# A change to a kernel

A Trainium2 kernel in raw Bass. Each change is traced through the code before it is run; then its result is given, and at the end why.

## The inputs

From the reference program:

~~~python
D_MODEL = 1024
BATCH = 1
SEQ = 256
DEPTH = 2
N_MEM = 256
MLA_HEADS = 4
MLA_Q_RANK = 256
MLA_KV_RANK = 128
MLA_NOPE_DIM = 64
MLA_ROPE_DIM = 32
MLA_V_DIM = 64
FOX_HEADS = 6
FOX_HEAD_DIM = 64
FOX_GATE_BIAS_MEAN = 3.0
DIL_HEADS = 6
DIL_HEAD_DIM = 64
DILATED_PAIRS = ((128, 1), (512, 4), (2048, 16))
D_MIX = MLA_HEADS * MLA_V_DIM + FOX_HEADS * FOX_HEAD_DIM + DIL_HEADS * DIL_HEAD_DIM
IN_SPLITS = (MLA_Q_RANK, MLA_KV_RANK, MLA_ROPE_DIM,
             3 * FOX_HEADS * FOX_HEAD_DIM, FOX_HEADS,
             3 * DIL_HEADS * DIL_HEAD_DIM)
IN_COLS = sum(IN_SPLITS)
XATTN_HEADS = 4
N_EXPERTS = 16
N_GROUPS = 4
EXPERTS_PER_GROUP = N_EXPERTS // N_GROUPS
TOP_K = 2
D_EXPERT = 256
ROPE_THETA = 10000.0
Q_BLOCK = 128
DIL_BLOCK = 64
NORM_EPS = 1e-5
NEG_INF = -1e30
DEEPNORM_ALPHA = (2 * DEPTH) ** 0.25
DEEPNORM_BETA = (8 * DEPTH) ** -0.25
kernel_name = "hybrid_mla_fox_dilated_moe_deepnorm"
~~~

The reference program's inputs, by name, type and shape:

~~~text
x: float32 [1, 256, 1024]
mem: float32 [1, 256, 1024]
positions: int32 [1, 256]
w_in: float32 [2, 1024, 2726]
b_forget: float32 [2, 6]
mla_q_gain: float32 [2, 256]
mla_kv_gain: float32 [2, 128]
mla_w_uq: float32 [2, 256, 384]
mla_w_ukv: float32 [2, 128, 512]
w_mix_out: float32 [2, 1024, 1024]
ln_mix_g: float32 [2, 1024]
ln_mix_b: float32 [2, 1024]
xattn_w_q: float32 [2, 1024, 1024]
xattn_w_kv: float32 [2, 1024, 2048]
xattn_w_o: float32 [2, 1024, 1024]
ln_mem_g: float32 [2, 1024]
ln_mem_b: float32 [2, 1024]
router_w: float32 [1024, 16]
router_bias: float32 [16]
expert_w_gate: float32 [2, 16, 1024, 256]
expert_w_up: float32 [2, 16, 1024, 256]
expert_w_down: float32 [2, 16, 256, 1024]
ln_ffn_g: float32 [2, 1024]
ln_ffn_b: float32 [2, 1024]
~~~

## The kernel

This version passes the check below. Parts that the changes do not touch are left out, as marked.

~~~python
from contextlib import ExitStack
import numpy as np
import concourse.bass as bass
from concourse import mybir
F32 = mybir.dt.float32
F32R = mybir.dt.float32r
I32 = mybir.dt.int32
ALU = mybir.AluOpType
ACT = mybir.ActivationFunctionType
AX = mybir.AxisListType.X
P = 128
MLA_H, FOX_H, DIL_H, X_H = 4, 6, 6, 4
HD = 64
ROPE = 32
MLA_D, FOX_D, DIL_D = 96, 66, 64
QR, KVR = 256, 128
NE, NG, EPG, DE = 16, 4, 4, 256
# ... lines 18 to 21 left out
RAW = 12
SPL = 4
TURNED, VALUED = 3, 4
class Signal:
    def __init__(self, sem, per, ahead=0):
        self.sem, self.per, self.ahead = sem, per, ahead
    def at(self, layer, count):
        return layer * self.per + (self.ahead + count)
# ... lines 30 to 49 left out
def build(nc, x, mem, positions, w_in, b_forget, mla_q_gain, mla_kv_gain, mla_w_uq, mla_w_ukv, w_mix_out,
          ln_mix_g, ln_mix_b, xattn_w_q, xattn_w_kv, xattn_w_o, ln_mem_g, ln_mem_b, router_w, router_bias,
          expert_w_gate, expert_w_up, expert_w_down, ln_ffn_g, ln_ffn_b, out):
    _, T, DM = x.shape
    L = w_in.shape[0]
    TT = T // P
    KC = DM // P
    assert TT == 2 and KC == 8 and mem.shape[1] == T
    ALPHA = float((2 * L) ** 0.25)
    HEADS = MLA_H + FOX_H + DIL_H
# ... lines 60 to 69 left out
    index = {key: i for i, key in enumerate(stream)}
# ... lines 71 to 86 left out
    def lo_at(i):
        return RAW + i + 1
    def out_of_ring(i):
        return stream[i][1] == "MH0" or stream[i][1:] in (("U0", 0), ("U0", 1))
# ... lines 91 to 97 stand in the diff
    used_at = {i: n for n, i in enumerate(sorted(range(len(stream)), key=when_used))}
    def free_at(i):
        return SPL + used_at[i] + 1
    ring = [i for i in range(len(stream)) if not out_of_ring(i)]
    turn_of = {i: n for n, i in enumerate(ring)}
# ... lines 103 to 107 left out
    with ExitStack() as ctx:
        base = -(-nc.sbuf_base // 64) * 64
        place = [base]
        def sb(name, shape, dt=F32, at=None):
            size = int(np.prod(shape[1:])) * 4
            size = -(-size // 64) * 64
            if at is None:
                at = place[0]
                place[0] += size
            return nc.alloc_sbuf_tensor_at(name, shape, dt, offset=at), at + size
        raw, _ = sb("raw", [P, RAW, 1024])
        w_split, _ = sb("w_split", [P, 2, SPL, 1024], F32R)
        w_hi, w_lo = w_split[:, 0, :, :], w_split[:, 1, :, :]
        xs, _ = sb("xs", [P, TT, DM])
        xT_at = place[0]
        xT_hi, _ = sb("xT_hi", [P, KC, T], F32R)
        xT_lo, _ = sb("xT_lo", [P, KC, T], F32R)
        memT_hi, _ = sb("memT_hi", [P, KC, T], F32R)
        memT_lo, _ = sb("memT_lo", [P, KC, T], F32R)
        gb, _ = sb("gb", [P, 2, DM])
        ident, _ = sb("ident", [P, P])
# ... lines 129 to 132 left out
        ones, _ = sb("ones", [P, P], F32R)
# ... lines 134 to 141 left out
        st, _ = sb("st", [P, 8, 4])
# ... lines 143 to 148 left out
        earlier, _ = sb("earlier", [P, EPG, EPG])
# ... lines 150 to 172 left out
        kv_work = place[0]
        kTx, _ = sb("kTx", [P, KC, T])
        vx, _ = sb("vx", [P, TT, DM])
        head_work = place[0]
# ... lines 177 to 185 left out
        scaled, e6 = sb("scaled", [P, TT, DM], at=head_work + 4 * DM)
# ... lines 187 to 200 left out
        assert m6 <= m3
        junk_end, n1 = sb("junk_end", [P, DM], at=work)
        scaled_end, n2 = sb("scaled_end", [P, TT, DM], at=n1)
        assert n2 <= m2
# ... lines 205 to 210 stand in the diff
        silu, m3a = sb("silu", [P, 2, DE], at=m2a)
        aT_hi, m4a = sb("aT_hi", [P, 2, 2, P], F32R, at=m3a)
        aT_lo, m5a = sb("aT_lo", [P, 2, 2, P], F32R, at=m4a)
        rt, m6a = sb("rt", [P, 16, TT * NE], at=m5a)
        assert m6a <= xT_end
        ov_up, o1 = sb("ov_up", [P, KC, 2 * DE], at=work)
# ... lines 217 to 236 left out
        bank = [ctx.enter_context(nc.psum_tensor(f"bank{i}", [P, 512], F32)) for i in range(8)]
# ... lines 238 to 240 left out
        def signal(name, per, ahead=0):
            return Signal(sem(name), per, ahead)
# ... lines 243 to 265 left out
        def job_done(l, name):
            if name in turning:
                return turned.sem, turned.at(l, turning.index(name) + 1)
            return split_free, free_at(index[l, name, last_of[name]])
        def banks(l, name):
            return [bank[2 * pair[l][name]], bank[2 * pair[l][name] + 1]]
        early_kept = signal("early_kept", 1)
        keys_moved = signal("keys_moved", 1, 1)
        raw_in = [sem(f"raw_in{i}") for i in range(RAW)]
        hi_ready = sem("hi_ready")
        lo_ready = sem("lo_ready")
        split_free = sem("split_free")
        turned = signal("turned", 7)
        job_a = signal("job_a", evac_a[0][-1])
        job_v = signal("job_v", evac_v[0][-1])
        x_ready = signal("x_ready", 6, 2)
        ln_nmean = signal("ln_nmean", 6)
# ... lines 283 to 287 left out
        x_half = signal("x_half", 1)
# ... lines 289 to 293 left out
        ln_scaled = signal("ln_scaled", 6)
# ... lines 295 to 308 left out
        o_done = signal("o_done", HEADS + X_H)
        o_hi = signal("o_hi", HEADS // 2 + X_H)
        o_lo = signal("o_lo", HEADS // 2 + X_H)
        rms_step = signal("rms_step", 2)
        fz_v = signal("fz_v", 2)
# ... lines 314 to 321 stand in the diff
        ranked = signal("ranked", 2)
        sel_ready = signal("sel_ready", TT)
        gs_done = signal("gs_done", 1)
        gs_ready = signal("gs_ready", 1)
        xg_done = signal("xg_done", KC)
        xg_a = signal("xg_a", KC)
# ... lines 328 to 340 left out
        ov_in = [sem(f"ov_in{l}") for l in range(L)]
# ... lines 342 to 369 left out
        feat = lambda w: w.rearrange("(k p) n -> p k n", p=P)
# ... lines 371 to 406 left out
        def _(sp):
            def tokens(t):
                sp.dma_start(xs[:, t, :], x[0][t * P:(t + 1) * P, :]).then_inc(x_in[t], 16)
            tokens(0)
            def load(i):
                sp.wait_ge(lo_ready, lo_at(i - RAW))
                for dst, src in pieces_of(i):
                    sp.dma_start(dst, src).then_inc(raw_in[i % RAW], 16)
            def pieces_of(i):
                l, name, j = stream[i]
                slot = i % RAW
# ... lines 418 to 433 left out
                if name in ("MH0", "MH1"):
                    c0 = 0 if name == "MH0" else 256
                    return [(row.rearrange("p (k n) -> p k n", k=4), feat(xattn_w_kv[l])[:, 4 * j:4 * j + 4, c0:c0 + 256])]
                src, c0 = {"MK0": (xattn_w_kv, 0), "MK1": (xattn_w_kv, 512), "ME1": (xattn_w_kv, 512), "MV0": (xattn_w_kv, 1024),
                           "MV1": (xattn_w_kv, 1536), "WO0": (w_mix_out, 0), "WO1": (w_mix_out, 512),
                           "XQ0": (xattn_w_q, 0), "XQ1": (xattn_w_q, 512), "XO0": (xattn_w_o, 0),
                           "XO1": (xattn_w_o, 512)}[name]
# ... lines 441 to 446 stand in the diff
                    sp.dma_start(pos_i[:, :], positions[0].rearrange("(t p) -> p t", p=P),
                                 allow_slow_non_contiguous=True).then_inc(pos_in, 16)
                    sp.dma_start(mem_tok[:, :, :], mem[0].rearrange("(t p) d -> p t d", p=P)).then_inc(mem_in, 16)
            sp.wait_ge(x_ready.sem, x_ready.at(L - 1, 5))
            sp.dma_start(out[0][0:P, :], xs[:, 0, :]).then_inc(out_sent, 16)
            sp.wait_ge(end_half.sem, end_half.at(L - 1, 1))
            sp.dma_start(out[0][P:2 * P, 0:DM // 2], xs[:, 1, 0:DM // 2]).then_inc(out_sent, 16)
            sp.wait_ge(x_ready.sem, x_ready.at(L - 1, 6))
            sp.dma_start(out[0][P:2 * P, DM // 2:DM], xs[:, 1, DM // 2:DM]).then_inc(out_sent, 16)
            sp.wait_ge(out_sent, 48)
# ... lines 457 to 462 left out
        def split_hi(act, i):
            w = width(i)
            act.wait_ge(raw_in[i % RAW], landed_value[i])
            if i in turn_of:
                act.wait_ge(split_free, slot_freed(i))
            nc.scalar.activation(halves_of(i)[0][:, 0:w], raw[:, i % RAW, 0:w], ACT.Copy).then_inc(hi_ready, 1)
        def split_lo(dve, i):
            w = width(i)
            dve.wait_ge(hi_ready, hi_at(i))
            hi, lo = halves_of(i)
            nc.vector.tensor_tensor(lo[:, 0:w], raw[:, i % RAW, 0:w], hi[:, 0:w].bitcast(F32), ALU.subtract).then_inc(lo_ready, 1)
# ... lines 474 to 478 left out
        def _(pool):
            nc.gpsimd.memset(ident[:, :], 0.0).then_inc(ident_in, 1)
# ... lines 481 to 498 left out
            nc.gpsimd.memset(nmean[:, :], -1.0 / DM).then_inc(const_pool, 1)
# ... lines 500 to 516 left out
                def step(ins):
                    ins.then_inc(const_pool, 1)
                    steps[0] += 1
                    pool.wait_ge(const_pool, steps[0])
# ... lines 521 to 536 left out
            def rotate(l, dst, src, n_heads, half, step, n0):
# ... lines 538 to 540 left out
                x1, x2 = src[:, :, :, 0:half], src[:, :, :, half:2 * half]
# ... lines 542 to 545 left out
                nc.gpsimd.tensor_tensor(t[0], x1, c_, ALU.mult).then_inc(rope_step.sem, 1)
                nc.gpsimd.tensor_tensor(t[1], x2, s_, ALU.mult).then_inc(rope_step.sem, 1)
                nc.gpsimd.tensor_tensor(t[2], x1, s_, ALU.mult).then_inc(rope_step.sem, 1)
                nc.gpsimd.tensor_tensor(t[3], x2, c_, ALU.mult).then_inc(rope_step.sem, 1)
                pool.wait_ge(rope_step.sem, rope_step.at(l, n0 + 4))
                nc.gpsimd.tensor_tensor(dst[:, :, :, 0:half], t[0], t[1], ALU.subtract).then_inc(rope_step.sem, 1)
                nc.gpsimd.tensor_tensor(dst[:, :, :, half:2 * half], t[2], t[3], ALU.add).then_inc(rope_step.sem, 1)
            def norm(l, n, g_dram, b_dram):
                pool.wait_ge(x_ready.sem, x_ready.at(l, 2 * n))
# ... lines 555 to 568 left out
            pool.wait_ge(raw_in[index[0, "FV", 1] % RAW], landed_value[index[0, "FV", 1]])
            pool.nop().then_inc(paused_p, 1)
            small(0)
            pool.dma_start(rbias[:, :], router_bias.rearrange("(a n) -> a n", a=1).to_broadcast([P, NE])).then_inc(bias_in, 16)
            pool.wait_ge(mem_in, 16)
            for l in range(L):
# ... lines 575 to 579 left out
                pool.wait_ge(job_a.sem, job_a.at(l, evac_a[l][job["A"]]))
                pool.nop().then_inc(paused_p, 1)
                sq = sm1[:, 0:2, :]
                nc.gpsimd.tensor_scalar(sq, sq, 1.0, EPS, ALU.mult, ALU.add).then_inc(rms_step.sem, 1)
# ... lines 584 to 590 left out
                pool.wait_ge(job_a.sem, job_a.at(l, evac_a[l][job["UQ"]]))
                rotate(l, mq[:, :, :, HD:HD + ROPE], mq[:, :, :, HD:HD + ROPE], MLA_H, 16, 2, 6)
                for t in range(TT):
                    nc.gpsimd.tensor_copy(mk[:, t, :, HD:HD + ROPE],
                                          kf[:, t, 0:ROPE].unsqueeze(1).to_broadcast([P, MLA_H, ROPE]))\
                        .then_inc(rope_step.sem, 1)
                if l == 0:
                    dilated_masks()
                for n, (name, q) in enumerate((("DQ", dq), ("DK", dk))):
                    pool.wait_ge(job_a.sem, job_a.at(l, evac_a[l][job[name]]))
# ... lines 601 to 606 stand in the diff
                with pool.If(over > 0):
                    pool.wait_ge(split_free, free_at(index[l, f"D{NE - 1}", 1]))
                    pool.nop().then_inc(paused_p, 1)
                    with pool.Fori(0, EPG) as e:
# ... lines 611 to 615 left out
                        pool.dma_start(ov_down[:, :, :], feat(expert_w_down[l].rearrange("(g e) k n -> g e k n", g=NG)[which][e])).then_inc(ov_in[l], 16)
        @block.scalar
        def _(act):
# ... lines 619 to 628 left out
            def wait_job(l, name):
                act.wait_ge(*job_done(l, name))
            def turn_x(l, name, t):
                wait_job(l, name)
                for h, b in enumerate(banks(l, name)):
                    nc.scalar.activation(xT_hi[:, 4 * h:4 * h + 4, t * P:(t + 1) * P],
                                         b[:, :].rearrange("p (k m) -> p k m", k=4), ACT.Copy).then_inc(job_a.sem, 1)
            def turn_later(l):
                for h, b in enumerate(banks(l, "XT1")):
# ... lines 638 to 641 left out
                    nc.scalar.activation(xT_hi[:, 4 * h:4 * h + 4, P:2 * P],
                                         b[:, :].rearrange("p (k m) -> p k m", k=4), ACT.Copy).then_inc(job_a.sem, 1)
            def keep_tokens(l, t):
                act.wait_ge(x_ready.sem, x_ready.at(l, TT + t + 1))
                nc.scalar.activation(xs_hi[:, t, :], xs[:, t, :], ACT.Copy).then_inc(xs_a.sem, 1)
            def copy_job(l, name, dst, w):
                wait_job(l, name)
                for t, b in enumerate(banks(l, name)):
                    nc.scalar.activation(dst(t), w(b), ACT.Copy).then_inc(job_a.sem, 1)
# ... lines 651 to 659 left out
            def evac_pT(l, h):
                act.wait_ge(pt_done.sem, pt_done.at(l, h + 1))
                act.wait_ge(o_done.sem, o_done.at(l, h - 1))
                nc.scalar.activation(turned_of(h), B_PT[:, 0:3 * P], ACT.Copy).then_inc(pT_ready.sem, 1)
            def exps(l, h):
# ... lines 665 to 668 left out
                for t in range(TT):
                    if h < HEADS:
                        act.wait_ge(s_masked.sem, s_masked.at(l, 2 * h + t + 1))
                        sl = slice(0, P) if t == 0 else slice(P, 3 * P)
                        src, scale = probs_of(h)[:, sl], -1.0
                    else:
                        sl = slice(t * T, (t + 1) * T)
                        src, scale = score_bank(h)[:, sl], 1.0 / 16.0
# ... lines 677 to 679 left out
            def evac_o(l, h):
                if h < HEADS:
                    n = h // 2
                    act.wait_ge(o_done.sem, o_done.at(l, h + 1))
# ... lines 684 to 739 left out
            for l in range(L):
# ... lines 741 to 752 left out
                for t, b in enumerate(banks(l, "A")):
                    for g, (c0, n) in enumerate(((0, QR), (QR, KVR))):
                        nc.scalar.activation(junk[:, t * 512 + c0:t * 512 + c0 + n], b[:, c0:c0 + n], ACT.Square,
                                             scale=float(n) ** -0.5, accum_out=sm1[:, g, t:t + 1]).then_inc(job_a.sem, 1)
# ... lines 757 to 785 left out
                nc.scalar.activation(st[:, 7, 1:2], mhalf[:, 0:1], ACT.Exp).then_inc(warmed, 1)
                for i in turns[l][1]:
                    split_hi(act, i)
                for s in range(HEADS + VALUED):
# ... lines 790 to 799 left out
                    if l and index[l, "MH1", 1] in turns[l][s]:
                        wait_job(l, "MH1")
                        for u in range(2):
                            nc.scalar.activation(kTx[:, 2 + u, :], banks(l, "MH1")[0][:, u * T:(u + 1) * T], ACT.Copy)\
                                .then_inc(job_a.sem, 1)
# ... lines 805 to 860 left out
                ahead(ACT.Exp, 3)
                for h, b in enumerate(banks(l, "XT1c")):
                    if h == 0:
                        act.wait_ge(half_turned.sem, half_turned.at(l, 1))
                    else:
# ... lines 866 to 877 stand in the diff
                    nc.scalar.activation(kept[:, :, :], bank[7][:, :].rearrange("p (c t) -> p c t", c=2), ACT.Copy)\
                        .then_inc(early_kept.sem, 1)
                for i in range(u + 1, u + 4):
                    split_hi(act, i)
                for f in range(KC):
# ... lines 883 to 920 left out
        def _(dve):
# ... lines 922 to 926 left out
            dve.nop().then_inc(lo_ready, RAW)
# ... lines 928 to 950 left out
            def constants():
# ... lines 952 to 954 left out
                nc.vector.tensor_copy(ones[:, :], ones_f[:, :]).then_inc(fp_tables, 1)
# ... lines 956 to 965 left out
            def wait_job(l, name):
                dve.wait_ge(*job_done(l, name))
            def turn_x(l, name, t):
                for h in range(2):
                    turn_half(l, name, t, h)
# ... lines 971 to 982 left out
            def softmax_max(l, h):
                dve.wait_ge(s_done.sem, s_done.at(l, h + 1))
                if h < HEADS:
# ... lines 986 to 989 left out
                    scale = float(MLA_D if h < MLA_H else HD) ** -0.5
                    for t in range(TT):
                        sl = slice(0, P) if t == 0 else slice(P, 3 * P)
                        nc.vector.tensor_tensor_reduce(probs_of(h)[:, sl], score_bank(h)[:, sl], mask[:, P - P * t:2 * P], -scale, 3e38,
                                                       ALU.add, ALU.min, nmx[:, h, t:t + 1]).then_inc(s_masked.sem, 1)
# ... lines 995 to 1000 left out
            def softmax_norm(l, h):
                dve.wait_ge(e_ready.sem, e_ready.at(l, 2 * h + 2))
                if MLA_H + FOX_H <= h < HEADS:
                    dve.nop().then_inc(paused_v, 1)
                    k = h - MLA_H - FOX_H
                    for t in range(TT):
                        sl = slice(0, P) if t == 0 else slice(P, 3 * P)
                        nc.vector.tensor_tensor_reduce(probs_of(h)[:, sl], probs_of(h)[:, sl], dilcount[:, P - P * t:2 * P], 1.0, 0.0,
                                                       ALU.mult, ALU.add, sm[:, h, t:t + 1]).then_inc(counted.sem, 1)
# ... lines 1010 to 1016 left out
            def evac_pT(l, h):
# ... lines 1018 to 1020 left out
                if h >= 2:
                    dve.wait_ge(o_done.sem, o_done.at(l, HEADS if h == HEADS + 1 else h - 1))
                w = 3 * P if h < HEADS else 4 * P
                nc.vector.tensor_copy(turned_of(h), B_PT[:, 0:w]).then_inc(pT_ready.sem, 1)
            def evac_o(l, h):
                n_ = h // 2 if h < HEADS else h - HEADS // 2
                dve.wait_ge(o_hi.sem, o_hi.at(l, n_ + 1))
# ... lines 1028 to 1034 left out
            def add(l, n_, t, h, product, signal_):
                half = xs[:, t, 512 * h:512 * h + 512]
                nc.vector.scalar_tensor_tensor(half, half, ALPHA, product, ALU.mult, ALU.add,
                                               accum_out=st[:, 2 * n_ + t, 2 * h:2 * h + 1]).then_inc(signal_.sem, 1)
            def mean(l, n_, t):
                k = 2 * n_ + t
                nc.vector.tensor_scalar(st[:, k, 1:2], st[:, k, 0:1], st[:, k, 2:3], -1.0 / DM, ALU.add, ALU.mult)\
                    .then_inc(ln_nmean.sem, 1)
# ... lines 1043 to 1049 left out
                add(l, 1, t, 1, banks(l, "XO1")[t][:, :], tile_added)
# ... lines 1051 to 1058 left out
            def add_experts(l, t):
                for h in range(2):
                    dve.wait_ge(summed.sem, summed.at(l, 2 * t + h + 1))
                    add(l, 2, t, h, bank[2 * t + h][:, :], acc_read)
                dve.wait_ge(acc_read.sem, acc_read.at(l, 2 * t + 2))
                mean(l, 2, t)
            def scale(l, n_, t):
                k = 2 * n_ + t
                dve.wait_ge(gb_in.sem, gb_in.at(l, 32 * (n_ + 1)))
# ... lines 1068 to 1073 stand in the diff
                                               ALU.mult, ALU.add).then_inc(signal_.sem, 1)
            def factors(l, n_, t):
                dve.wait_ge(ln_scaled.sem, ln_scaled.at(l, 2 * n_ + t + 1))
                if n_ == 0:
                    dve.wait_ge(ln_rstd.sem, ln_rstd.at(l, t + 1))
                    return
                k = 2 * n_ + t
                dve.wait_ge(ln_std.sem, ln_std.at(l, k - 1))
                nc.vector.reciprocal(st[:, k, 3:4], st[:, k, 3:4]).then_inc(ln_inv.sem, 1)
                dve.wait_ge(ln_inv.sem, ln_inv.at(l, k - 1))
# ... lines 1084 to 1086 left out
            def norm_halves(l, n_, t, first):
                factors(l, n_, t)
                norm_part(l, n_, t, slice(0, DM // 2), first)
                norm_part(l, n_, t, slice(DM // 2, DM), x_ready)
            R = [rt[:, i, :] for i in range(16)]
# ... lines 1092 to 1099 left out
            def stepper(l):
                def step(*together):
                    for ins in together:
                        ins.then_inc(route.sem, 1)
                        q[0] += 1
                    dve.wait_ge(route.sem, route.at(l, q[0]))
                return step
            def router_groups(l):
                q[0] = 0
                step = stepper(l)
# ... lines 1110 to 1116 stand in the diff
                                             rbias[:, :].unsqueeze(1).to_broadcast([P, TT, NE]), ALU.add))
                four = R[3].rearrange("p (g i) -> p g i", i=EPG)
                first, second = four[:, :, 0:EPG:2], four[:, :, 1:EPG:2]
                more, both = (R[i][:, 0:2 * TT * NG].rearrange("p (g i) -> p g i", i=2) for i in (4, 5))
                across, within, score = (G4(R[i]) for i in (6, 7, 8))
# ... lines 1122 to 1173 left out
            def full_group(l):
                dve.wait_ge(counted_over.sem, counted_over.at(l, 1))
                nc.vector.scalar_tensor_tensor(fl[:, NG:2 * NG], iota[:, 0:NG], -1.0, fl[:, 0:NG], ALU.add, ALU.mult).then_inc(counted_over.sem, 1)
                dve.wait_ge(counted_over.sem, counted_over.at(l, 2))
                nc.vector.tensor_reduce(fl[:, 2 * NG:2 * NG + 2], fl[:, 0:2 * NG].rearrange("p (a g) -> p a g", a=2),
                                        AX, ALU.add).then_inc(counted_over.sem, 1)
                dve.wait_ge(counted_over.sem, counted_over.at(l, 3))
                nc.vector.tensor_copy(flag[0:1, 0:2], fl[0:1, 2 * NG:2 * NG + 2]).then_inc(flag_ready.sem, 3)
            def act_of(l, e, par):
                dve.wait_ge(silu_ready.sem, silu_ready.at(l, e + 1))
                nc.vector.scalar_tensor_tensor(act_a[:, par, :], silu[:, par, :], gs[:, e:e + 1],
                                               bank[par][:, DE:2 * DE], ALU.mult, ALU.mult).then_inc(a_ready.sem, 1)
# ... lines 1186 to 1234 left out
            for l in range(L):
# ... lines 1236 to 1365 left out
                scale(l, 1, 0)
                norm_x(l, 1, 0)
                for j in range(2):
                    split_lo(dve, index[l, "RT", j])
                if l + 1 < L:
                    split_lo(dve, index[l + 1, "MH0", 1])
# ... lines 1372 to 1383 stand in the diff
                place_tokens(l, 1)
                over_full(l)
# ... lines 1386 to 1391 stand in the diff
                    nc.vector.tensor_tensor(xg_lo[:, f, :, :].rearrange("p g s -> p (g s)"), bank[XG_BANKS[f]][:, :],
                                            xg_hi[:, f, :, :].rearrange("p g s -> p (g s)").bitcast(F32), ALU.subtract)\
                        .then_inc(xg_v.sem, 1)
# ... lines 1395 to 1437 left out
        def _(pe):
# ... lines 1439 to 1447 left out
            pe.nop().then_inc(split_free, SPL)
            pe.nop().then_inc(ov_used.sem, 1)
            pe.nop().then_inc(keys_moved.sem, 1)
            pe.nop().then_inc(x_ready.sem, 2)
# ... lines 1452 to 1455 left out
            def ready(l, name):
                n = job[name]
                if jobs[n][1]:
                    pe.wait_ge(job_a.sem, job_a.at(l, evac_a[l][n]))
                if jobs[n][2]:
                    pe.wait_ge(job_v.sem, job_v.at(l, evac_v[l][n]))
            def open_job(l, name):
                before = held_by(l, name)
                if before:
                    ready(l, before)
# ... lines 1466 to 1468 left out
            def by_tile(l):
                open_job(l, "A")
                parts = {}
                for t, b in enumerate(banks(l, "A")):
                    last_half = evac_v[l][job[f"XT{t}"]]
                    pe.wait_ge(job_v.sem, job_v.at(l, last_half - 1))
                    for j in range(4):
# ... lines 1476 to 1486 left out
                        if t == TT - 1:
                            ins.then_inc(split_free, 1)
            def rows(l, name, j, xhl, w, chunks=None, per=2):
# ... lines 1490 to 1493 left out
                for k in range(per):
                    kc = per * j + k
# ... lines 1496 to 1499 left out
                ins.then_inc(split_free, 1)
            def columns(l, name, j, xhl):
# ... lines 1502 to 1504 left out
                for k in range(2):
                    kc = 2 * j + k
                    r = tuple(v[:, kc, :] for v in xhl)
                    for cb in range(4):
                        lhs = tuple(v[:, k * 512 + cb * P:k * 512 + (cb + 1) * P] for v in parts)
                        ins = product(banks(l, name)[cb // 2][:, (cb % 2) * T:(cb % 2 + 1) * T], lhs, r,
                                      kc == 0 and cb % 2 == 0, kc == KC - 1 and cb % 2 == 1, shared=True)
                ins.then_inc(split_free, 1)
            xT, memT, mixT, latT = (xT_hi, xT_lo), (memT_hi, memT_lo), (mixT_hi, mixT_lo), (latT_hi, latT_lo)
            KINDS = {"MK0": (columns, memT), "MK1": (columns, memT), "ME1": (columns, memT), "XQ0": (columns, xT), "XQ1": (columns, xT),
# ... lines 1515 to 1529 stand in the diff
                if name == "MH1":
                    if j == 0:
                        open_job(l, name)
                    half_columns(l, name, j, banks(l, name)[0])
# ... lines 1534 to 1536 left out
                if name == "XO0":
                    pe.wait_ge(o_lo.sem, o_lo.at(l, HEADS // 2 + j + 1))
                if name in KINDS:
                    f, *args = KINDS[name]
# ... lines 1541 to 1546 stand in the diff
                for f in range(KC):
                    ins = nc.tensor.transpose(banks(l, name)[f // 4][:, (f % 4) * P:(f % 4 + 1) * P],
                                              xs[:, t, f * P:(f + 1) * P], ident[:, :])
                ins.then_inc(turned.sem, 1)
            def high_first(l, name, turned_by):
                open_job(l, name)
                w_parts = sub_in(index[l, name, 0])
                for t_ in turned_by:
                    pe.wait_ge(job_a.sem, job_a.at(l, evac_a[l][job[t_]]))
                for high in (True, False):
# ... lines 1557 to 1559 left out
                    for kc in range(2):
                        for cb in range(4):
                            o = banks(l, name)[cb // 2][:, (cb % 2) * T:(cb % 2 + 1) * T]
                            hi, lo = (v[:, kc * 512 + cb * P:kc * 512 + (cb + 1) * P] for v in w_parts)
                            if high:
                                nc.tensor.matmul(o, hi, xT_hi[:, kc, :], start=kc == 0 and cb % 2 == 0, stop=False,
                                                 skip_group_check=True)
                                nc.tensor.matmul(o, lo, xT_hi[:, kc, :], start=False, stop=False, skip_group_check=True)
                            else:
                                ins = nc.tensor.matmul(o, hi, xT_lo[:, kc, :], start=False, stop=False,
                                                       skip_group_check=True)
                ins.then_inc(split_free, 1)
            def keep_busy(n):
                for _ in range(n):
                    nc.tensor.matmul(bank[7][:, :], ones[:, :], memT_hi[:, 0:2, :].rearrange("p k t -> p (k t)"),
                                     start=True, stop=True)
# ... lines 1576 to 1653 left out
            def head_values(l, h):
# ... lines 1655 to 1659 left out
                if h < HEADS:
# ... lines 1661 to 1668 left out
                    ins.then_inc(o_done.sem, 2)
                else:
# ... lines 1671 to 1677 left out
                    ins.then_inc(o_done.sem, 1)
            def experts_up(l, e, js):
                for j in js:
# ... lines 1681 to 1683 left out
                    for k in range(2):
                        kc = 2 * j + k
# ... lines 1686 to 1688 left out
                    ins.then_inc(split_free, 1)
# ... lines 1690 to 1695 left out
            def experts_down(l, e):
                par, first, last = e % 2, e % EPG == 0, e % EPG == EPG - 1
                pe.wait_ge(aT_v.sem, aT_v.at(l, e + 1))
                for c_ in range(2):
# ... lines 1700 to 1706 left out
                    ins.then_inc(split_free, 1)
            def expert_turn(l, e):
# ... lines 1709 to 1711 left out
                experts_up(l, e + 1, (1,))
                turn_a(l, e, e % 2)
                experts_up(l, e + 1, (2, 3))
# ... lines 1715 to 1723 stand in the diff
                        ins = nc.tensor.matmul(bank[4 + t][:, 0:NG], (ones if s < t else upto)[:, :],
                                               ing_r[:, s * NG:(s + 1) * NG], start=s == 0, stop=s == t)
                    if t == 0:
                        ins.then_inc(ranked.sem, 1)
                for s in range(TT):
                    ins = nc.tensor.matmul(bank[5][:, NG:2 * NG], ones[:, :], ing_r[:, s * NG:(s + 1) * NG],
# ... lines 1730 to 1753 left out
            def place_gates(l):
                pe.wait_ge(route.sem, route.at(l, route.per))
# ... lines 1756 to 1779 left out
            def first_groups(l):
                scatter(l, 0, range(2))
                pe.wait_ge(y_v.sem, y_v.at(l, 2))
                for h in range(2):
                    if h:
                        pe.wait_ge(aT_v.sem, aT_v.at(l, NE))
                    sum_up(l, 1, 0, h, y_hi)
            def last_down(l):
                e = NE - 1
                pe.wait_ge(aT_v.sem, aT_v.at(l, e + 1))
                for h in range(2):
                    for c_ in range(2):
# ... lines 1792 to 1795 left out
                        if h == 1:
                            ins.then_inc(split_free, 1)
# ... lines 1798 to 1851 left out
            for l in range(L):
# ... lines 1853 to 1901 left out
                ins.then_inc(turned.sem, 1)
# ... lines 1903 to 1956 left out
                for t, b in enumerate(banks(l, "XO1")):
                    for j in range(4):
                        if t == 0:
                            out_parts[j] = sub_in(index[l, "XO1", j])
                        for k in range(2):
                            kc = 2 * j + k
                            lhs = tuple(v[:, kc, t * P:(t + 1) * P] for v in mixT)
                            r = tuple(v[:, k * 512:(k + 1) * 512] for v in out_parts[j])
                            ins = product(b[:, :], lhs, r, kc == 0, kc == KC - 1)
# ... lines 1966 to 1972 stand in the diff
                for j in range(2):
                    sub_in(index[l, "RT", j])
                logits = banks(l, "RT")[0]
                def score_tokens(t, h, name):
                    chunks = range(4 * h, 4 * h + 4)
                    slot = slot_of(index[l, "RT", h])
                    o = P * t
                    pe.wait_ge(job_a.sem, job_a.at(l, evac_a[l][job[name]] - 1 + h))
                    for kc in chunks:
                        c = slice((kc % 4) * NE, (kc % 4) * NE + 64)
                        nc.tensor.matmul(logits[:, o:o + P], xT_hi[:, kc, t * P:(t + 1) * P], w_split[:, :, slot, c],
                                         start=t == 0 and kc == 0, stop=False, skip_group_check=True)
                    pe.wait_ge(job_v.sem, job_v.at(l, evac_v[l][job[name]] - 1 + h))
                    for kc in chunks:
                        c = slice((kc % 4) * NE, (kc % 4) * NE + 64)
                        ins = nc.tensor.matmul(logits[:, o:o + 64], xT_lo[:, kc, t * P:(t + 1) * P], w_hi[:, slot, c],
# ... lines 1989 to 2009 stand in the diff
                gather(l)
                experts_up(l, 0, range(4))
                turn_sel(l)
                for e in range(NE - 1):
# ... lines 2014 to 2041 left out
~~~

## The check

Each version is built for the chip and then run in the instruction-level simulator with its race detector on. The run must end, and the outputs must be finite and agree with the reference within bounds. A version can fail by a data race, a semaphore race, a deadlock, NaN or inf, wrong values, a read of memory that it has not written, or a refusal by the build. The simulator fills memory that was never written with NaN and refuses most reads of bytes that still belong to an earlier tile.

## Change 1, to the kernel above

~~~diff
--- before.py
+++ after.py
@@ -91,7 +91,7 @@
     def when_used(i):
         l, name, j = stream[i]
         if (name, j) == ("MH0", 0):
-            return index[l - 1, "RT", 0] - 0.5
+            return index[l - 1, "RT", 1] + 0.5
         if name == "U0" and j < 2:
             return index[l, "U0", 2] - 0.5 + 0.1 * j
         return i
@@ -205,6 +205,11 @@
         xs_hi, x1 = sb("xs_hi", [P, TT, DM], F32R, at=m3)
         xs_lo, x2 = sb("xs_lo", [P, TT, DM], F32R, at=x1)
         assert x2 <= m4
+        router_k, y1 = sb("router_k", [P, KC, NE], at=x1)
+        shift_k, y2 = sb("shift_k", [P, KC], at=y1)
+        logit, y3 = sb("logit", [P, TT * NE], at=y2)
+        shift, y4 = sb("shift", [P, NE], at=y3)
+        assert y4 <= head_work and x1 >= kv_work + 8192
         xT_end = xT_at + 4 * 2 * KC * T
         selT, m1a = sb("selT", [P, NG, T], F32R, at=xT_at)
         act_a, m2a = sb("act_a", [P, 2, DE], at=m1a)
@@ -314,8 +319,13 @@
         fz_a = signal("fz_a", 2)
         aug = signal("aug", 2)
         rope_step = signal("rope_step", 26)
-        route = signal("route", 31)
-        group_at = 14
+        route = signal("route", 30)
+        group_at = 13
+        shift_in = signal("shift_in", 32)
+        shift_summed = signal("shift_summed", 4)
+        scaled_half = signal("scaled_half", 1)
+        first_scored = signal("first_scored", 1)
+        logit_v = signal("logit_v", 1 + 2 * TT)
         counted_over = signal("counted_over", 3)
         xs_a = signal("xs_a", TT)
         xs_v = signal("xs_v", TT)
@@ -441,6 +451,12 @@
                 return [(row.rearrange("p (k n) -> p k n", k=2), feat(src[l])[:, 2 * j:2 * j + 2, c0:c0 + 512])]
             for i in range(len(stream)):
                 load(i)
+                for l in range(L):
+                    if i == index[l, "XO1", 2] + RAW:
+                        sp.wait_ge(o_done.sem, o_done.at(l, HEADS + X_H))
+                        sp.dma_start(router_k[:, :, :], feat(router_w)).then_inc(shift_in.sem, 16)
+                        sp.dma_start(shift_k[:, :], ln_mem_b[l].rearrange("(k p) -> p k", p=P),
+                                     allow_slow_non_contiguous=True).then_inc(shift_in.sem, 16)
                 if i == index[0, "A", 2]:
                     tokens(1)
                 if i == index[0, "FV", 3]:
@@ -601,6 +617,14 @@
                     rotate(l, q[:, :, :, :], q[:, :, :, :], DIL_H, 32, 1, 14 + 6 * n)
                 deviation(l)
                 norm(l, 1, ln_mem_g, ln_mem_b)
+                pool.wait_ge(shift_in.sem, shift_in.at(l, 32))
+                nc.gpsimd.tensor_tensor(router_k[:, :, :], router_k[:, :, :],
+                                        shift_k[:, :].unsqueeze(2).to_broadcast([P, KC, NE]), ALU.mult)\
+                    .then_inc(shift_summed.sem, 1)
+                for n_, k in enumerate((4, 2, 1)):
+                    pool.wait_ge(shift_summed.sem, shift_summed.at(l, n_ + 1))
+                    nc.gpsimd.tensor_tensor(router_k[:, 0:k, :], router_k[:, 0:k, :], router_k[:, k:2 * k, :], ALU.add)\
+                        .then_inc(shift_summed.sem, 1)
                 norm(l, 2, ln_ffn_g, ln_ffn_b)
                 over = overflow(pool, l, paused_p)
                 which = pool.value_load(flag[0:1, 1:2], min_val=0, max_val=NG - 1)
@@ -866,12 +890,11 @@
                         wait_job(l, "XT1c")
                     nc.scalar.activation(xT_hi[:, 4 * h:4 * h + 4, P:2 * P],
                                          b[:, :].rearrange("p (k m) -> p k m", k=4), ACT.Copy).then_inc(job_a.sem, 1)
+                wait_job(l, "RT")
+                act.wait_ge(logit_v.sem, logit_v.at(l, 1 + 2 * TT))
+                nc.scalar.activation(rt[:, 0, :], logit[:, :], ACT.Exp, scale=-1.0).then_inc(job_a.sem, 1)
+                keep_tokens(l, 1)
                 split_hi(act, u)
-                wait_job(l, "RT")
-                nc.scalar.activation(rt[:, 0::15, :].rearrange("p a (t e) -> p t a e", t=TT),
-                                     banks(l, "RT")[0][:, 0:TT * P].rearrange("p (t a e) -> p t a e", t=TT, a=2)[:, :, :, 0:NE],
-                                     ACT.Exp, scale=-1.0).then_inc(job_a.sem, 1)
-                keep_tokens(l, 1)
                 nc.scalar.activation(st[:, 7, 0:1], mhalf[:, 0:1], ACT.Silu).then_inc(warmed, 1)
                 if l + 1 < L:
                     wait_job(l + 1, "MH0")
@@ -1068,6 +1091,19 @@
                 dve.wait_ge(ln_nmean.sem, ln_nmean.at(l, k + 1))
                 nc.vector.scalar_tensor_tensor(scaled_of(n_)[:, t, :], xs[:, t, :], st[:, k, 1:2], gb[:, 0, :],
                                                ALU.add, ALU.mult).then_inc(ln_scaled.sem, 1)
+            def scale_part(l, t, c, signal_):
+                k = 2 + t
+                dve.wait_ge(ln_nmean.sem, ln_nmean.at(l, k + 1))
+                nc.vector.scalar_tensor_tensor(scaled[:, t, c], xs[:, t, c], st[:, k, 1:2], gb[:, 0, c], ALU.add, ALU.mult)\
+                    .then_inc(signal_.sem, 1)
+            def logits_of(l, t):
+                lg, o = banks(l, "RT")[0], P * t
+                z, rstd = logit[:, t * NE:(t + 1) * NE], st[:, 2 + t, 3:4]
+                nc.vector.scalar_tensor_tensor(z, lg[:, o:o + NE], rstd, shift[:, :], ALU.mult, ALU.add)\
+                    .then_inc(logit_v.sem, 1)
+                dve.wait_ge(logit_v.sem, logit_v.at(l, 2 * t + 2))
+                nc.vector.scalar_tensor_tensor(z, lg[:, o + 64:o + 64 + NE], rstd, z, ALU.mult, ALU.add)\
+                    .then_inc(logit_v.sem, 1)
             def norm_part(l, n_, t, c, signal_):
                 k = 2 * n_ + t
                 nc.vector.scalar_tensor_tensor(xs[:, t, c], scaled_of(n_)[:, t, c], st[:, k, 3:4], gb[:, 1, c],
@@ -1110,7 +1146,6 @@
                 if l == 0:
                     dve.wait_ge(bias_in, 16)
                 dve.wait_ge(job_a.sem, job_a.at(l, evac_a[l][job["RT"]]))
-                step(nc.vector.tensor_tensor(R[0], R[0], R[15], ALU.mult))
                 step(nc.vector.tensor_scalar(R[1], R[0], 1.0, None, ALU.add))
                 step(nc.vector.reciprocal(R[2], R[1]))
                 step(nc.vector.tensor_tensor(by_tile(R[3], NE), by_tile(R[2], NE),
@@ -1372,12 +1407,20 @@
                 turn_half(l, "XT0c", 0, 0)
                 wait_job(l, "XO1")
                 add_tile(l, 1)
-                scale(l, 1, 1)
-                norm_halves(l, 1, 1, x_half)
+                scale_part(l, 1, slice(0, DM // 2), scaled_half)
+                scale_part(l, 1, slice(DM // 2, DM), ln_scaled)
                 turn_half(l, "XT0c", 0, 1)
                 turn_x(l, "XT1c", 1)
+                dve.wait_ge(first_scored.sem, first_scored.at(l, 1))
+                nc.vector.tensor_copy(shift[:, :], banks(l, "RT")[0][:, TT * P:TT * P + NE]).then_inc(logit_v.sem, 1)
+                dve.wait_ge(logit_v.sem, logit_v.at(l, 1))
+                logits_of(l, 0)
+                factors(l, 1, 1)
+                norm_part(l, 1, 1, slice(0, DM // 2), x_half)
+                wait_job(l, "RT")
+                logits_of(l, 1)
+                norm_part(l, 1, 1, slice(DM // 2, DM), x_ready)
                 u = index[l, "U0", 2]
-                split_lo(dve, u)
                 router_groups(l)
                 place_tokens(l, 0)
                 choose(l, 0)
@@ -1386,6 +1429,7 @@
                 low_tokens(l, 0)
                 choose(l, 1)
                 low_tokens(l, 1)
+                split_lo(dve, u)
                 split_lo(dve, u + 1)
                 for f in range(KC):
                     dve.wait_ge(xg_a.sem, xg_a.at(l, f + 1))
@@ -1515,15 +1559,16 @@
                      "MV0": (rows, memT, 512), "MV1": (rows, memT, 512), "WO0": (rows, mixT, 512),
                      "WO1": (rows, mixT, 512), "XO0": (rows, mixT, 512), "XO1": (rows, mixT, 512),
                      "A": (rows, xT, A_W)}
-            def half_columns(l, name, j, b):
+            def half_columns(l, name, j, b, ks=range(4)):
                 parts = sub_in(index[l, name, j])
-                for k in range(4):
+                for k in ks:
                     kc = 4 * j + k
                     r = tuple(v[:, kc, :] for v in memT)
                     for cb in range(2):
                         lhs = tuple(v[:, k * T + cb * P:k * T + (cb + 1) * P] for v in parts)
                         ins = product(b[:, cb * T:(cb + 1) * T], lhs, r, kc == 0 and cb == 0, kc == KC - 1 and cb == 1, shared=True)
-                ins.then_inc(split_free, 1)
+                if 3 in ks:
+                    ins.then_inc(split_free, 1)
                 return ins
             def gemm(i):
                 l, name, j = stream[i]
@@ -1541,6 +1586,13 @@
                     f(l, name, j, *args)
                 else:
                     rows(l, name, j, xT, cols[name][1])
+            def turn_scaled(l):
+                pe.wait_ge(ln_scaled.sem, ln_scaled.at(l, 3))
+                open_job(l, "XT0c")
+                for f in range(KC):
+                    ins = nc.tensor.transpose(banks(l, "XT0c")[f // 4][:, (f % 4) * P:(f % 4 + 1) * P],
+                                              scaled[:, 0, f * P:(f + 1) * P], ident[:, :])
+                ins.then_inc(turned.sem, 1)
             def turn_x(l, name, t, count):
                 pe.wait_ge(x_ready.sem, x_ready.at(l, count))
                 open_job(l, name)
@@ -1715,9 +1767,10 @@
                 experts_down(l, e)
             def gather(l):
                 if l + 1 < L:
+                    half_columns(l + 1, "MH0", 0, bank[7], range(3, 4))
                     half_columns(l + 1, "MH0", 1, bank[7])
                 else:
-                    keep_busy(11)
+                    keep_busy(13)
                 pe.wait_ge(route.sem, route.at(l, group_at))
                 for t in range(TT):
                     for s in range(t + 1):
@@ -1966,7 +2019,7 @@
                         if t == 1:
                             ins.then_inc(split_free, 1)
                         if t == 1 and j == 2:
-                            turn_x(l, "XT0c", 0, 3)
+                            turn_scaled(l)
                     if t == 0:
                         ins.then_inc(tile_done.sem, 1)
                 open_job(l, "RT")
@@ -1989,21 +2042,24 @@
                                                start=False, stop=t == TT - 1 and kc == KC - 1, skip_group_check=True)
                     return ins
                 score_tokens(0, 0, "XT0c")
+                pe.wait_ge(shift_summed.sem, shift_summed.at(l, 4))
+                nc.tensor.matmul(logits[:, TT * P:TT * P + NE], ones[:, :].bitcast(F32), router_k[:, 0, :],
+                                 start=False, stop=False, skip_group_check=True)
                 if l + 1 < L:
-                    half_columns(l + 1, "MH0", 0, bank[7])
+                    half_columns(l + 1, "MH0", 0, bank[7], range(3))
                 else:
-                    keep_busy(10)
-                pe.wait_ge(x_half.sem, x_half.at(l, 1))
+                    keep_busy(4)
+                pe.wait_ge(scaled_half.sem, scaled_half.at(l, 1))
                 pe.wait_ge(tile_added.sem, tile_added.at(l, TT))
                 for f in range(KC):
                     if f == KC // 2:
-                        pe.wait_ge(x_ready.sem, x_ready.at(l, 4))
+                        pe.wait_ge(ln_scaled.sem, ln_scaled.at(l, 4))
                     ins = nc.tensor.transpose(banks(l, "XT1c")[f // 4][:, (f % 4) * P:(f % 4 + 1) * P],
-                                              xs[:, 1, f * P:(f + 1) * P], ident[:, :])
+                                              scaled[:, 1, f * P:(f + 1) * P], ident[:, :])
                     if f == KC // 2 - 1:
                         ins.then_inc(half_turned.sem, 1)
                 ins.then_inc(turned.sem, 1)
-                score_tokens(0, 1, "XT0c")
+                score_tokens(0, 1, "XT0c").then_inc(first_scored.sem, 1)
                 for h in range(2):
                     ins = score_tokens(1, h, "XT1c")
                 ins.then_inc(split_free, 2)
~~~

### Trace

1. The hunks, in order.
 - `when_used`: MH0 piece 0 is counted as freed after RT piece 1.
 - SBUF: `router_k`, `shift_k`, `logit` and `shift` are placed at `x1`, over the head of `xs_lo`.
 - Signals: `route` goes 31 to 30 and `group_at` 14 to 13. New are `shift_in` 32, `shift_summed` 4, `scaled_half` 1, `first_scored` 1 and `logit_v` 5.
 - SP: two DMAs follow load `XO1,2 + RAW`.
 - Pool: four products and sums run between the two `norm` calls.
 - ACT: Exp reads `logit`; `split_hi(act, u)` moves down.
 - DVE: `scale_part` and `logits_of` are added, the `R[0]*R[15]` step goes, tile 1 is reordered, and `split_lo(dve, u)` moves down.
 - PE: `half_columns` takes `ks`, `turn_scaled` is added, MH0 piece 0 is cut 3+1, a shift matmul goes into the RT bank, XT1c is transposed from `scaled`, and `first_scored` is raised.

2. Arithmetic. Before, logits came from the normalised token. Now PE transposes `scaled = (x - mean) * g`, and `logits_of` forms `rstd * lg + shift`, then adds `rstd` times the second 64-column half. Multiplying two exponentials becomes one exponential of a sum. `shift` should be b·W: `router_k * shift_k`, folds of 4, 2 and 1 over k, then a `ones` matmul over partitions. Both sides use the `(k p)` layout, so the value is right.

3. Space and aliasing. `router_k` is 512 bytes, `shift_k` 64 padded, `logit` 128 and `shift` 64, so 768 bytes from `x1`. The asserts put them between `kv_work + 8192` (the start of `vx`) and `head_work`. Could the DMA overwrite live `vx`? SP waits `o_done.at(l, HEADS + X_H)`, raised after the last cross-attention values. Could `low_tokens` overwrite `logit` or `shift` early? It follows `router_groups`, which waits `job_a` RT, which follows the Exp read, which waits all five `logit_v`. Closed both ways.

4. SP hang? SP stops at `o_done` after issuing 12 pieces past XO1,2. The heads do not need pieces beyond those, since four split slots bound how far splitting can run ahead. Nothing printed closes a cycle. `shift_in` is awaited at 32, the full count of two DMAs. The layer-1 increments follow layer-1 `o_done`, and PE reaches that only after it has waited layer-0 `shift_summed`.

5. Pool. The first product raises `shift_summed` to 1. The folds wait 1, 2, 3 and raise 2, 3, 4. PE waits 4. All operands are SBUF. `norm(l, 2)` waits `x_ready` 4, which now depends on PE having `shift_summed` 4; Pool raises that before `norm(l, 2)`, so there is no cycle.

6. `logit_v` counts: shift copy 1; tile 0 gives 2, waits 2, gives 3; tile 1 gives 4, waits `2*1+2 = 4`, gives 5. ACT waits `1 + 2*2 = 5`. Consistent. `rstd` for tile 0 comes from the factors of `norm_x(l, 1, 0)`; for tile 1 `factors(l, 1, 1)` runs first. Each instruction of `logits_of` has one PSUM tensor input, which is legal on VectorE.

7. Route. One `step` is removed, 31 to 30 and 14 to 13. `rt[:, 0, :]` has 32 columns in (t e) order, as `logit` has. `rt` lies over xT, but Exp follows `wait_job(l, "RT")`, so the last xT read is over.

8. MH0. Pieces k=0..2 run after `score_tokens(0, 0)`, and k=3 in `gather`, where `split_free` is raised since `3 in ks`. RT raises its 2 at the end of tile 1, before that. The +0.5 in `when_used` matches. The start flag at kc 0 stays in the first part. `sub_in` is called twice for the piece; its body is left out.

9. Transposes. `turn_scaled` waits `ln_scaled` 3, raised by `scale(l, 1, 0)`. XT1c waits `scaled_half` 1, then `ln_scaled` 4, raised by the two `scale_part` calls. `scale` for tile 0 has already waited `gb_in`. Good.

10. The ACT/DVE order around tile 1. ACT does the XT1c copies, waits RT, waits `logit_v`, does Exp, then `keep_tokens(l, 1)`, which waits `x_ready` 4. DVE raises that after `logits_of(l, 1)`, without needing Exp. `split_hi(u)` follows, and `split_lo(u)` now follows `low_tokens(l, 1)`. No cycle.

11. The RT bank. Its columns: tile 0 writes 0..127, tile 1 128..255, shift 256..271, all in `banks(l, "RT")[0]`, one 512-column bank. The shift matmul has `start=False`. The only start was `t == 0 and kc == 0`, so columns 256..271 have clear bits and are overwritten. Later tile 1 matmuls have no start, so values hold.

12. Who orders DVE reads of that bank against PE writes? DVE: `dve.wait_ge(first_scored.sem, ...)`, then `tensor_copy(shift, banks(l, "RT")[0][:, TT*P:...])`, then `logits_of(l, 0)` reading columns 0..15 and 64..79. PE: `score_tokens(0, 1, "XT0c").then_inc(first_scored.sem, 1)`, then at once `score_tokens(1, h, "XT1c")`, writing columns 128..255 of the same bank and all four quadrants.

13. Does some wait inside `score_tokens(1, ...)` hold PE back? It waits `job_a` of XT1c (ACT's copies, made before ACT waits for `logit_v`) and `job_v` of XT1c (DVE's `turn_x(l, "XT1c", 1)`, before the `first_scored` wait). Neither comes after the copy or `logits_of(l, 0)`. PE never waits `logit_v`. Nothing orders the two.

14. Is the overlap met in time? PE's second-half low matmuls wait for the last `turn_x` half on DVE. DVE's next instructions after that half are the copy and the two tile 0 reads. Both start from the same event, so PE writes while DVE reads. In the previous order every read of this bank came after `wait_job(l, "RT")`; the new `logits_of(l, 1)` still does, while the copy and `logits_of(l, 0)` do not.

15. Are disjoint columns enough? The Trainium skill's PSUM page states that a TensorE write and a VectorE read on one bank and quadrant at the same time collide, even at different columns, and that guarding must be by bank rather than by address. All 128 partitions are read and written, so quadrants do not separate them.

16. Other operands: `ones.bitcast(F32)` with F32 `router_k` makes a plain fp32 matmul with 16 output columns. `router_w` is taken as two-dimensional; its other use is left out. No fault shown.

17. Weighing. Counts, aliasing, formula and wait cycles hold. The one fault is the RT bank: DVE reads the shift and tile 0 logits while PE still writes tile 1 logits there, with no order, in every layer. The bytes are disjoint, so values would survive a check by address alone; that is the remaining road to a pass. The forecast is a PSUM bank conflict.

Verdict before the run: it fails with a data race (chance of passing: 27 in 100).

### Result

The version failed with a data race.

~~~text
PsumBankConflict: PSUM bank conflict (core 0): DVE READ(bank4) and the earlier PE WRITE(bank4) both use PSUM bank 4, partitions 0-31, and nothing orders them: the earlier instruction is PE instruction #1362 and engine DVE is only synchronized with PE instructions through #1358.
Prior Instruction I-6819 :  PE Matmult out=[dt.float32@bank4_set+128:[[512, 128], [1, 128]]] in=[dt.float32r@w_split_50_set+2096:[[8192, 128], [4096, 2], [1, 64]], dt.float32r@xT_hi_52_set+896:[[2048, 128], [1, 128]]] start_tensor_calc=False stop_tensor_calc=False tile_size=(128, 128) tile_position=(0, 0) 
Current Instruction I-3716 : DVE TensorCopy wait:S[first_scored]>=1 out=[dt.float32@shift_127_set:[[16, 128], [1, 16]]] in=[dt.float32@bank4_set+256:[[512, 128], [1, 16]]]  update:S[logit_v]++1
~~~

## Trying a fix

Steps 12 to 15 found it. The DVE TensorCopy of bank4+256 waits only `first_scored`, thus PE #1358; PE #1362 writes tile 1 at bank4+128. Tile 0's `logits_of` reads share the slip. Giving tile 1 RT's second bank separates them and keeps the overlap.

~~~diff
--- before.py
+++ after.py
@@ -1098,5 +1098,5 @@
                     .then_inc(signal_.sem, 1)
             def logits_of(l, t):
-                lg, o = banks(l, "RT")[0], P * t
+                lg, o = banks(l, "RT")[t], P * t
                 z, rstd = logit[:, t * NE:(t + 1) * NE], st[:, 2 + t, 3:4]
                 nc.vector.scalar_tensor_tensor(z, lg[:, o:o + NE], rstd, shift[:, :], ALU.mult, ALU.add)\
@@ -2030,15 +2030,15 @@
                     chunks = range(4 * h, 4 * h + 4)
                     slot = slot_of(index[l, "RT", h])
-                    o = P * t
+                    o, logits = P * t, banks(l, "RT")[t]
                     pe.wait_ge(job_a.sem, job_a.at(l, evac_a[l][job[name]] - 1 + h))
                     for kc in chunks:
                         c = slice((kc % 4) * NE, (kc % 4) * NE + 64)
                         nc.tensor.matmul(logits[:, o:o + P], xT_hi[:, kc, t * P:(t + 1) * P], w_split[:, :, slot, c],
-                                         start=t == 0 and kc == 0, stop=False, skip_group_check=True)
+                                         start=kc == 0, stop=False, skip_group_check=True)
                     pe.wait_ge(job_v.sem, job_v.at(l, evac_v[l][job[name]] - 1 + h))
                     for kc in chunks:
                         c = slice((kc % 4) * NE, (kc % 4) * NE + 64)
                         ins = nc.tensor.matmul(logits[:, o:o + 64], xT_lo[:, kc, t * P:(t + 1) * P], w_hi[:, slot, c],
-                                               start=False, stop=t == TT - 1 and kc == KC - 1, skip_group_check=True)
+                                               start=False, stop=kc == KC - 1, skip_group_check=True)
                     return ins
                 score_tokens(0, 0, "XT0c")
~~~

`first_scored` now follows the last write to the first RT bank until `gather`, which waits for `route`. Tile 1 starts its own bank at kc 0, after PE has waited for `tile_added` and the first XT1c copy, so earlier readers are likely gone. The new risk is a left-out user of the second bank; a fault hidden behind the first, in the moved split or MH0 pieces, weighs more. A pass is likely. Chance of passing: 80 in 100.

The patched version passed the check.

The pass bears out the bank conflict as the fault and shows no second one. The patch cures it: DVE's early reads touch a bank that PE has finished writing, with no wait added. It gives up no overlap. It edits one line of the change, `lg, o = banks(l, "RT")[0], P * t`, and in `score_tokens` the bank and the `start` and `stop` flags, and it occupies RT's second bank. The `stop` edit was not tested alone, and the patched version was not run on a chip.

## Why change 1 failed

The rule is the PSUM page's in the Trainium skill: TensorE writing and VectorE reading one bank and quadrant at once collide, disjoint columns included. Before the change ACT's Exp was the printed reader of these logits, and its `wait_job(l, "RT")` put it after RT's last write to the bank. On overlap, the page reports error 1004 and mostly wrong data for colliding readers.

The trace in hindsight. The forecast was right. Steps 12, 13 and 15 decided it, and they hold. Step 14 argued timing from the second-half low matmuls; the write that the message names is an earlier, first-half high one, equally unordered. Steps 4, 6, 8 and 16 lean on left-out lines (split bounds, `norm_x`, `sub_in`, the other use of `router_w`). The patched version keeps what steps 3 to 10 examined and the operands of step 16, except that tile 1's logits are written to and read from the second bank, so those doubts are settled for the simulator.

To carry over. When a change lets one engine use part of a PSUM bank before another engine is done there, check whether the other goes on accessing that bank in the same 32-partition quadrants, even at other columns. A semaphore on the finished columns does not order the rest.
